# A change to a kernel

A Trainium2 kernel in raw Bass. Each change is traced through the code before it is run; then its result is given, and at the end why.

## The inputs

From the reference program:

~~~python
D_MODEL = 1024
BATCH = 1
SEQ = 256
DEPTH = 2
N_MIXERS = 4
GROUP_WIDTH = D_MODEL // N_MIXERS
HEADS = 4
HEAD_DIM = GROUP_WIDTH // HEADS
CONV_WIDTH = 3
SGU_CHUNK = 128
GLA_KEY_DIM = HEAD_DIM // 2
GLA_GATE_RANK = 16
GLA_GATE_NORMALIZER = 16.0
LA_CHUNK = 16
D_FF = 2816
N_EXPERTS = 8
TOP_K = 2
D_FF_EXPERT = 3584
N_MOD = 6
N_DENSE_LAYERS = (DEPTH + 1) // 2
N_MOE_LAYERS = DEPTH // 2
EPS = 1e-6
PROJ_SIZES = (
    GROUP_WIDTH, GROUP_WIDTH, GROUP_WIDTH,
    GROUP_WIDTH, GROUP_WIDTH,
    HEADS * GLA_KEY_DIM, HEADS * GLA_KEY_DIM, GROUP_WIDTH,
    GLA_GATE_RANK, GROUP_WIDTH,
    GROUP_WIDTH, GROUP_WIDTH, GROUP_WIDTH, GROUP_WIDTH,
)
IN_PROJ_WIDTH = sum(PROJ_SIZES)
N_EVEN = (DEPTH + 1) // 2
N_ODD = DEPTH // 2
RMS_EPS = 1e-6
GDN_HEADS = 4
GDN_DK = 128
GDN_DV = 128
GDN_QK_W = GDN_HEADS * GDN_DK
GDN_V_W = GDN_HEADS * GDN_DV
GDN_CONV = 4
GDN_CHUNK = 64
POOL_WINDOWS = (2, 4, 8, 16)
POOL_GROUPS = len(POOL_WINDOWS)
POOL_GROUP_W = 128
ATT_DH = 128
def setup_inputs(seed=0):
    out = dict(first_inputs(seed))
    for name, value in second_inputs(seed + 1).items():
        if name != "x":
            out[name + "_2"] = value
    return out
def setup_inputs(seed=0):
    import zlib
    import numpy as np
    out = dict(_drawn_inputs(seed))
    spreads = {}
    factors = {'norm_mix_g': 2.978,
     'norm_ffn_g': 3.814,
     'final_norm_g': 2.713,
     'sgu_norm_g': 8.0,
     'sgu_b': 8.0,
     'gla_b_gate': 6.918,
     'gla_norm_g': 8.0,
     'hgrn_lower_bounds': 5.284,
     'hgrn_norm_g': 8.0,
     'ada_b_2': 3.76,
     'norm_mix_2': 8.0,
     'norm_ffn_2': 6.972,
     'gdn_norm_2': 8.0,
     'pool_scale_2': 2.834,
     'att_q_norm_2': 8.0,
     'att_k_norm_2': 21.583,
     'ffn_conv_b_2': 26.535}
    for name, (base, spread) in spreads.items():
        noise = np.random.default_rng([zlib.crc32(name.encode()), seed]).standard_normal(out[name].shape)
        drawn = base * np.exp(spread * noise) if base else spread * noise
        out[name] = jnp.asarray(drawn.astype(out[name].dtype))
    for name, factor in factors.items():
        out[name] = (out[name] * factor).astype(out[name].dtype)
    return out
~~~

## The kernel

This version passes the check below. Parts that the changes do not touch are left out, as marked.

~~~python
from contextlib import ExitStack
import concourse.bass as bass
import numpy as np
from concourse import mybir
F32 = mybir.dt.float32
F32R = mybir.dt.float32r
ALU = mybir.AluOpType
ACT = mybir.ActivationFunctionType
AX = mybir.AxisListType.X
P = 128
D = 1024
KD = D // P
T = 256
NT = T // P
EPS = 1e-6
SLOT = 2048
COLS = 256
RING = 6
MODS = 6 * KD
MOD_SLOTS = MODS * P // COLS
MOD_LEAD = 2 * KD * P // COLS
MOD_GROUP = 3
MOD_WIDE = SLOT
MOD_BLOCKS = MODS * P // MOD_WIDE
D_FF = 2816
D_FFE = 3584
EXPERTS = 8
DENSE_CHUNKS = D_FF // COLS
EXPERT_CHUNKS = D_FFE // COLS
# ... lines 30 to 35 left out
ATT_GROUPS = 3
# ... lines 37 to 46 left out
class Steps:
    def __init__(self, sem, names):
        self.sem, self.names, self.count = sem, names.split(), 0
    def step(self, name):
        assert self.names[self.count % len(self.names)] == name, (name, self.names[self.count % len(self.names)])
        self.count += 1
        return self.sem, 1
    def at(self, name, use):
        return self.sem, use * len(self.names) + self.names.index(name) + 1
# ... lines 56 to 62 left out
    at, place = 0, {}
# ... lines 64 to 115 left out
    at, out = 0, {}
# ... lines 117 to 120 left out
def build_program(nc, x_in, params_in, consts_in, stream_in, out, plan=PLAN):
# ... lines 122 to 126 left out
    with ExitStack() as ctx:
        def sb(name, shape):
            return ctx.enter_context(nc.sbuf_tensor(name, shape, F32))
        def sem(name):
            return ctx.enter_context(nc.semaphore(name))
        def steps(name, names):
            return Steps(sem(name), names)
        work_n = 16888
        down_high = ctx.enter_context(nc.sbuf_tensor("down_high", [P, D], F32R))
# ... lines 136 to 153 left out
        flag = ctx.enter_context(nc.sbuf_tensor("flag", [P, 1], mybir.dt.int32))
# ... lines 155 to 164 left out
        def bank(i, a=0, b=512):
            return banks[i][:, a:b] if i < 6 else pair[:, 512 * (i - 6) + a:512 * (i - 6) + b]
        def const(name):
            a, n = const_at[name]
            return consts[:, a:a + n]
# ... lines 170 to 174 left out
        def take(n):
            taken[0] += n
            assert taken[0] <= work_n, taken[0]
            return work[:, taken[0] - n:taken[0]]
# ... lines 179 to 207 left out
        used = [taken[0]]
        taken[0] = 0
        logits = take(NT * 8).rearrange("p (t e) -> p t e", t=NT)
        rk_gt = take(64).rearrange("p (a b) -> p a b", a=8)
        rk_eq = take(64).rearrange("p (a b) -> p a b", a=8)
        rank = take(NT * 8).rearrange("p (t e) -> p t e", t=NT)
        top = take(NT)
# ... lines 215 to 227 stand in the diff
        up_high = [rounded["hT"][:, :, :].rearrange("p k t -> p (k t)"), pflat_r[:, 2560:2560 + SLOT]]
        expert_out = pflat[:, 1024:2048]
        pick = pflat[:, 2048:2048 + NT * P].rearrange("p (t m) -> p t m", t=NT)
        put_back = pflat[:, 2304:2304 + T]
        taken[0] = 0
        qkv = take(12 * T).rearrange("p (n t) -> p n t", n=12)
# ... lines 234 to 237 left out
        spread = take(2 * 8 * P).rearrange("p (a n m) -> p a n m", a=2, n=8)
# ... lines 239 to 248 left out
        X = pflat[:, 0:1024].rearrange("p (t n) -> p t n", t=NT)
# ... lines 250 to 271 left out
        mod_ring = work[:, mod_at:mod_at + MOD_GROUP * SLOT].rearrange("p (b n) -> p b n", b=MOD_GROUP)
        mod_acc = work[:, work_n - MODS * P:work_n].rearrange("p (b n) -> p b n", b=MOD_BLOCKS)
# ... lines 274 to 280 left out
        weights_here = [sem(f"weights_here{i}") for i in range(RING)]
        weights_used = sem("weights_used")
        x_here, params_here, consts_here, stored = sem("x_here"), sem("params_here"), sem("consts_here"), sem("stored")
        cond_act = steps("cond_act", "cond")
        mod_here = [sem(f"mod_here{b}") for b in range(MOD_GROUP)]
        lead_here = [sem(f"lead_here{k}") for k in range(KD)]
        mod_part = sem("mod_part")
        mod_zero = steps("mod_zero", "zero")
# ... lines 289 to 292 left out
        ffn_out = sem("ffn_out")
# ... lines 294 to 297 left out
        ffn_half = sem("ffn_half")
        high_act = steps("high_act", "h")
        low_pool = steps("low_pool", "h")
        split_high = sem("split_high")
        split_low = sem("split_low")
        ffn_mid = sem("ffn_mid")
        ffn_silu = sem("ffn_silu")
        ffn_hid = sem("ffn_hid")
        ffn_conv = sem("ffn_conv")
        zero_pool = steps("zero_pool", "zero")
        lb_vec = steps("lb_vec", "max d sum inv lb om")
        lb_act = steps("lb_act", "exp")
# ... lines 310 to 313 left out
        hgrn_vec = steps("hgrn_vec", "add sig f key run dist ku")
        v_pool = steps("v_pool", "vg0 vg1 vh0 vh1")
        la_pe = steps("la_pe", " ".join(f"{n}{m}" for m in "gh" for n in ("tr", "sa", "sb", "u0", "u1", "o", "ms")))
        la_act = steps("la_act", " ".join(f"{n}{m}" for m in "gh" for n in ("ku", "osq", "root")))
        la_vec = steps("la_vec", " ".join(f"{n}{m}" for m in "gh" for n in (
            ["sa", "sb"] + [f"st{c}" for c in range(1, NCH)] + ["rn", "on", "y"])))
        sgu_pool = steps("sgu_pool", "w")
        sgu_act = steps("sgu_act", "sq root")
# ... lines 322 to 331 stand in the diff
            passes.append(dict(
# ... lines 333 to 338 stand in the diff
                tokens=sem(f"moe_tokens{r}"),
                up_high=sem(f"moe_up_high{r}"),
                up_low=sem(f"moe_up_low{r}"),
                down_high=sem(f"moe_down_high{r}"),
                down_low=sem(f"moe_down_low{r}"),
                hid_low=sem(f"moe_hid_low{r}"),
                silu=sem(f"moe_silu{r}"),
                hid=sem(f"moe_hid{r}"),
                turned=sem(f"moe_turned{r}"),
                hid_t=sem(f"moe_hid_t{r}"),
                outs=sem(f"moe_outs{r}"),
                scattered=sem(f"moe_scattered{r}"),
                added=sem(f"moe_added{r}")))
# ... lines 352 to 376 left out
        SPLITS = 2 * (DENSE_CHUNKS - 1)
# ... lines 378 to 405 left out
        def cond_of(m):
            return cond[:, 0 if plan[m].startswith("first") else 1, :]
# ... lines 408 to 441 left out
        def is_first(e, c=0):
            return isinstance(e, int) and e == 0 and c in (0, 1)
        def is_last(e, c=EXPERT_CHUNKS - 1):
            return isinstance(e, int) and e == EXPERTS - 1 and c == EXPERT_CHUNKS - 1
        def more_tokens(eng):
            eng.wait_ge(*moe_vec.at("flag", 0))
# ... lines 448 to 493 left out
        def _(pool):
            def first_mixers(l):
# ... lines 496 to 501 left out
                else:
                    pool.wait_ge(mod_part, KD)
                for buf in (gq, gqe, hq, hqe):
                    last = pool.memset(buf, 0.0)
                last.then_inc(*zero_pool.step("zero"))
# ... lines 507 to 524 left out
            def even_mixers(n):
# ... lines 526 to 550 left out
                last.then_inc(*gdn_pool.step("ident"))
            def feed_forward(n):
                first, before = place[f"ffn{n}"] + 2, dense_before[n] * SPLITS
# ... lines 554 to 556 left out
                def low(r, q):
                    at = (first + r // 2 * 3 + r % 2) % RING
                    pool.wait_ge(split_high, q + (before + 1))
                    pool.tensor_tensor(ring_r[:, at, :], ring[:, at, :], f32(w_high[r]), ALU.subtract)\
                        .then_inc(split_low, 1)
# ... lines 562 to 572 left out
        def _(act):
# ... lines 574 to 582 left out
            act.activation(lbw[:, 1:3, :], lbw[:, 1:3, :], ACT.Exp).then_inc(*lb_act.step("exp"))
            def norm(n, which):
# ... lines 585 to 591 left out
                act.wait_ge(*norm_pe.at("sum", u))
# ... lines 593 to 601 left out
            def load_modulation(m, group, blocks=range(MOD_GROUP)):
                act.wait_ge(mod_part, group * MOD_GROUP + (parts_before(m) - MOD_GROUP + blocks[-1] + 1))
# ... lines 604 to 620 left out
            def first_mixers(l):
                n = firsts[l]
                act.wait_ge(*glow_pe.at("glow", l))
                act.activation(glow[0:16, :], bank(4, 0, T)[0:16, :], ACT.Copy).then_inc(*gla_act.step("glow"))
# ... lines 625 to 652 left out
                for m in "gh":
                    w = 2 * P if m == "g" else 4 * P
                    act.wait_ge(*la_pe.at("tr" + m, l))
                    act.activation(ku_tok[:, 0:w], bank(5, 0, w), ACT.Copy).then_inc(*la_act.step("ku" + m))
# ... lines 657 to 660 left out
                       .then_inc(*la_act.step("root" + m))
            def router(n):
                act.wait_ge(*moe_pe.at("turned", 0))
                for b in range(4):
                    last = act.activation(h_tok[:, b // 2, b % 2 * 512:b % 2 * 512 + 512], bank(b), ACT.Copy)
                last.then_inc(*moe_act.step("turned"))
                act.wait_ge(*moe_vec.at("neg", 0))
# ... lines 668 to 680 stand in the diff
                    act.wait_ge(m["gathered"], e + 1)
                    for b in range(2):
                        act.activation(gathered_high[:, 4 * b:4 * b + 4, :],
                                       bank(6 + b).rearrange("p (k m) -> p k m", k=4), ACT.Copy)\
                           .then_inc(m["tokens_high"], 1)
                def high(half, s, e, i, free):
                    act.wait_ge(m["here"][(moe_first + s + half) % RING],
                                e * (16 * EXPERT_ROUNDS) + i * 16 + 16 * ((base + s + half) // RING + 1))
                    if free is not None:
                        act.wait_ge(m["used"], free + half)
                    act.activation(up_high[half], ring[:, (moe_first + s + half) % RING, :], ACT.Copy)\
# ... lines 692 to 704 left out
                def visit(e):
                    def step(i, u, c):
                        g = e * EXPERT_CHUNKS + i * 2 + u
                        if c in MOD_LOADS and r == 0 and next_layer < len(plan):
                            load_modulation(next_layer, e, [MOD_LOADS.index(c)])
                        two_on = not (isinstance(e, int) and e == EXPERTS - 1 and c in (EXPERT_CHUNKS - 2, EXPERT_CHUNKS - 1))
                        act.wait_ge(m["turned"], g + 1)
                        if not is_first(e, c):
# ... lines 713 to 718 stand in the diff
                            silu(g + 1, 1 - u, is_first(e, c) and c == 0, g * 3 + (base + 4))
                        if c == EXPERT_CHUNKS - 2 and not is_last(e):
                            evacuate_tokens(e + 1)
                        if two_on:
                            high(1, 3 * u + 5, e, i, g * 3 + (base + 3))
                        if not is_last(e, c):
                            high_down(3 * u + (5 if is_last(e, c + 1 if isinstance(c, int) else 0) else 7), e, i,
                                      g * 3 + (base + 5))
                        if c == EXPERT_CHUNKS - 1:
                            act.wait_ge(m["used"], base + 3 * MOE_CHUNKS if is_last(e) else g * 3 + (base + 5))
                            if not is_first(e):
                                act.wait_ge(m["scattered"], 2 * e)
                            for b in range(2):
# ... lines 732 to 740 stand in the diff
                high_down(4, 0, 0, None)
                each_expert(act, visit)
            def even_mixers(n):
                act.wait_ge(*gdn_vec.at("aabs", 0))
                act.activation(beta.rearrange("p (t h) -> p t h", t=NT), ab[:, :, 0:4], ACT.Exp, scale=-1.0)
                act.activation(anex, param("gdn_a_log_2"), ACT.Exp)
# ... lines 747 to 774 left out
                for l in range(LEVELS):
                    for t in range(NT):
                        act.wait_ge(*gdn_pe.at(f"y{l}{t}", 0))
                        act.activation(Y[:, t, :], bank(t), ACT.Copy).then_inc(*gdn_act.step(f"y{l}{t}"))
                act.wait_ge(*gdn_pe.at("v0", 0))
                act.activation(vnew[:, 0, :], bank(0), ACT.Copy).then_inc(*gdn_act.step("vn0"))
                act.wait_ge(*gdn_pe.at("w", 0))
                act.activation(wTn, bank(1), ACT.Copy, scale=-1.0).then_inc(*gdn_act.step("w"))
                act.wait_ge(*gdn_pe.at("s1", 0))
                act.activation(S1, bank(2), ACT.Copy).then_inc(*gdn_act.step("S1"))
                act.wait_ge(*gdn_pe.at("v1", 0))
                act.activation(vnew[:, 1, :], bank(3), ACT.Copy).then_inc(*gdn_act.step("vn1"))
# ... lines 787 to 798 left out
            def odd_mixers(n):
                def unit_exp(u):
                    w = ATT_GROUPS * (u % 2 + 1) * P
                    act.wait_ge(*att_vec["neg"].at("neg", u))
                    if u >= 2:
                        act.wait_ge(*att_pe["turned"].at("turned", u - 2))
                    act.activation(prob[:, u % 2, 0:w], logit[:, u % 2, 0:w], ACT.Exp, bias=neg_q[:, u:u + 1],
                                   accum_out=sum_q[:, u:u + 1]).then_inc(*att_act["exp"].step("exp"))
                def unit_turned(u):
                    blocks = ATT_GROUPS * (u % 2 + 1)
                    act.wait_ge(*att_pe["turned"].at("turned", u))
# ... lines 810 to 817 left out
                    last.then_inc(*att_act["turned"].step("turned"))
# ... lines 819 to 852 left out
            def feed_forward(n, kind):
# ... lines 854 to 867 left out
                act.activation(h_high[:, :, :], hT[:, :, :], ACT.Copy).then_inc(*high_act.step("h"))
# ... lines 869 to 913 left out
        def _(pe):
            def mm(o, a, b, start=True, stop=True):
                return pe.matmul(o, lhsT=a, rhs=b, start=start, stop=stop, skip_group_check=True)
# ... lines 917 to 953 left out
            def norm(n, which):
# ... lines 955 to 958 left out
                last.then_inc(*norm_pe.step("sum"))
            def normed(n, which, k):
                pe.wait_ge(*shift_act.at(f"h{k}", 2 * n + which))
            def la(l, m, between):
# ... lines 963 to 989 left out
                for tt in range(NT):
# ... lines 991 to 993 left out
                    for b in range(4):
                        if m == "g":
                            last = mm(bank(b), ku_tok[:, tt * P:tt * P + P], v_chunks[:, b * 512:b * 512 + 512])
                        else:
                            f, half = b // 2, b % 2
# ... lines 999 to 1020 left out
                mm(bank(4), const("half_ones"), osq).then_inc(*la_pe.step("ms" + m))
# ... lines 1022 to 1050 left out
            def even_mixers(n):
# ... lines 1052 to 1060 left out
                pe.wait_ge(*gdn_vec.at("spread", 0))
# ... lines 1062 to 1092 left out
                pe.wait_ge(*gdn_pool.at("ident", 0))
# ... lines 1094 to 1138 left out
                mm(bank(5), const("ones"), gosq[:, 512:1024]).then_inc(*gdn_pe.step("ms"))
# ... lines 1140 to 1146 left out
            def odd_mixers(n):
                first = place[f"in{n}"]
                def mean_square(q):
# ... lines 1150 to 1152 left out
                    mm(bank(2), const("ones"), qsq[:, q % 2, :]).then_inc(*att_pe["ms"].step("ms"))
# ... lines 1154 to 1166 left out
                def turn(u):
                    pe.wait_ge(*att_vec["prob"].at("prob", u))
                    if u:
                        pe.wait_ge(*att_act["turned"].at("turned", u - 1))
# ... lines 1171 to 1173 left out
                    last.then_inc(*att_pe["turned"].step("turned"))
                def values_of(u):
                    hp, h, qt = u // 4, u // 2 % 2, u % 2
                    pe.wait_ge(*att_act["turned"].at("turned", u))
# ... lines 1178 to 1181 left out
                    blocks = ATT_GROUPS * (qt + 1)
# ... lines 1183 to 1212 left out
            def router(n):
# ... lines 1214 to 1219 left out
                last.then_inc(*moe_pe.step("logits"))
                for tt in range(NT):
                    for k in range(KD):
                        a = k % 4 * P
                        last = pe.transpose(bank(2 * tt + k // 4, a, a + P), hT[:, k, tt * P:tt * P + P],
                                            const("ident"))
                last.then_inc(*moe_pe.step("turned"))
# ... lines 1227 to 1245 stand in the diff
                    pe.wait_ge(m["picks"], e + 1)
                    if isinstance(e, int) and e == 0:
# ... lines 1248 to 1254 stand in the diff
                        for tt in range(NT):
                            last = mm(pair[:, k * P:k * P + P], h_tok[:, tt, k * P:k * P + P], pick[:, tt, :],
                                      tt == 0, tt == 1)
                    last.then_inc(m["gathered"], 1)
                def up(half, s, g, u):
                    pe.wait_ge(m["up_low"], 2 * g + (half + 1))
                    low, high = (w.rearrange("p (k n) -> p k n", k=4)
                                 for w in (ring_r[:, (moe_first + s + half) % RING, :], up_high[half]))
                    for k in range(4):
                        d = 4 * half + k
                        mm(bank(2 + u), gathered_high[:, d, :], high[:, k, :], half == 0 and k == 0, False)
                        mm(bank(2 + u), gathered_high[:, d, :], low[:, k, :], False, False)
                        last = mm(bank(2 + u), gathered_low[:, d, :], high[:, k, :], False, half == 1 and k == 3)
                    last.then_inc(m["used"], 1)
                def scatter(e, half):
                    if half == 0:
                        pe.wait_ge(m["outs"], e + 1)
                        pe.wait_ge(m["backs"], e + 1)
# ... lines 1273 to 1276 left out
                    for q in range(4):
                        d = 4 * half + q
                        last = mm(pair[:, q * T:q * T + T], expert_out[:, d * P:d * P + P], put_back)
                    last.then_inc(m["scattered"], 1)
                def visit(e):
                    def step(i, u, c):
                        g = e * EXPERT_CHUNKS + i * 2 + u
                        if c == EXPERT_CHUNKS - 2 and not is_last(e):
                            gather(e + 1)
                        if not is_last(e, c):
                            if c == EXPERT_CHUNKS - 1:
                                pe.wait_ge(m["tokens"], 2 * e + 3)
                            if not (is_first(e, c) and c == 0):
                                pe.wait_ge(m["hid"], g)
                            up(0, 3 * u + 2, g + 1, 1 - u)
# ... lines 1292 to 1300 stand in the diff
                                pe.wait_ge(m["tokens"], 2 * e + 4)
                            up(1, 3 * u + 2, g + 1, 1 - u)
                        s = 3 * u + (2 if is_last(e, c) else 4)
                        at = (moe_first + s) % RING
                        pe.wait_ge(m["down_low"], g + 1)
                        pe.wait_ge(m["hid_low"], g + 1)
                        if c == 0 and not is_first(e):
                            pe.wait_ge(m["outs"], e)
                        hid_high, hid_low = ff_hid_r[:, u, 0:P], ff_hid_r[:, 2 + u, 0:P]
                        for b in range(2):
                            high, low = down_high[:, b * 512:b * 512 + 512], ring_r[:, at, b * 512:b * 512 + 512]
                            mm(bank(b), hid_high, high, c == 0, False)
                            mm(bank(b), hid_high, low, False, False)
                            mm(bank(b), hid_low, high, False, False)
                        for b in range(2):
                            last = mm(bank(b), ff_hid[:, u, P:T], ring[:, at, D + b * 512:D + b * 512 + 512],
                                      False, c == EXPERT_CHUNKS - 1)
                        last.then_inc(m["used"], 1)
                        if c in (0, 1) and not is_first(e):
                            scatter(e - 1, c)
# ... lines 1321 to 1395 left out
            pe.wait_ge(mod_part, KD)
            sum_modulation(5, lead_acc, 0, 2 * KD).then_inc(*mod_lead_pe.step("s"))
            for n, kind in enumerate(plan):
                if n:
                    pe.wait_ge(mod_part, parts_before(n + 1))
# ... lines 1401 to 1424 left out
        def _(dve):
            def tt(o, a, b, op):
                return dve.tensor_tensor(o, a, b, op)
            def ts(o, a, s1, s2, op0, op1):
                return dve.tensor_scalar(o, a, s1, s2, op0, op1)
            def stt(o, a, s, b, op0, op1):
                return dve.scalar_tensor_tensor(o, a, s, b, op0, op1)
            def lead_parts():
                for k in range(KD):
                    dve.wait_ge(lead_here[k], 16)
                    if k == 0:
                        last = ts(lead_acc, lead_ring[:, 0, :], cond_of(0)[:, 0:1], None, ALU.mult, ALU.bypass)
                    else:
                        dve.wait_ge(mod_part, k)
                        last = stt(lead_acc, lead_ring[:, k, :], cond_of(0)[:, k:k + 1], lead_acc, ALU.mult, ALU.add)
                    last.then_inc(mod_part, 1)
# ... lines 1441 to 1450 stand in the diff
            def modulation_lead(m):
                a = m * MODS
                dve.wait_ge(*mod_lead_pe.at("s", m))
                tt(mod[:, a:a + 2 * KD], bank(5, 0, 2 * KD), param("b_mod")[:, a:a + 2 * KD], ALU.add)\
                    .then_inc(*mod_lead.step("m"))
            def modulation_rest(m):
# ... lines 1457 to 1461 left out
                tt(mod[:, a:b], bank(7, 0, b - a), param("b_mod")[:, a:b], ALU.add).then_inc(*mod_rest.step("m"))
# ... lines 1463 to 1480 left out
            def lower_bounds():
# ... lines 1482 to 1486 left out
                dve.wait_ge(*lb_act.at("exp", 0))
                tt(lbw[:, 3, :], lbw[:, 1, :], lbw[:, 2, :], ALU.add).then_inc(*lb_vec.step("sum"))
                dve.wait_ge(*lb_vec.at("sum", 0))
                dve.reciprocal(lbw[:, 4, :], lbw[:, 3, :]).then_inc(*lb_vec.step("inv"))
                dve.wait_ge(*lb_vec.at("inv", 0))
# ... lines 1492 to 1495 left out
                ts(lbs[:, 1, 1, :], lbs[:, 1, 0, :], -1.0, 1.0, ALU.mult, ALU.add).then_inc(*lb_vec.step("om"))
                dve.wait_ge(*lb_vec.at("om", 0))
            def running(vec, l, run, log, dist, w):
# ... lines 1499 to 1505 left out
                tt(d[1], c[:, :, LA - 1:LA].to_broadcast(shape), c, ALU.subtract).then_inc(*vec.step("dist"))
# ... lines 1507 to 1543 left out
            def first_mixers(l):
# ... lines 1545 to 1548 left out
                ts(gz, bank(5, 0, T), param("gla_b_gate", LAYER[plan[firsts[l]]], 2), None, ALU.add, ALU.bypass).then_inc(*gla_vec.step("z"))
                dve.wait_ge(*gla_vec.at("z", l))
                stt(gt, gz, -1.0, gz, ALU.mult, ALU.max).then_inc(*gla_vec.step("abs"))
                dve.wait_ge(*hgrn_act.at("e", l))
                ts(hz, hz, 1.0, None, ALU.add, ALU.bypass).then_inc(*hgrn_vec.step("add"))
                dve.wait_ge(*hgrn_vec.at("add", l))
# ... lines 1555 to 1561 left out
                ts(hkey, hf, -1.0, 1.0, ALU.mult, ALU.add).then_inc(*hgrn_vec.step("key"))
                dve.wait_ge(*gla_act.at("ln", l))
                stt(gz, gz, 0.0, gt, ALU.min, ALU.subtract).then_inc(*gla_vec.step("min"))
# ... lines 1565 to 1568 left out
                dve.wait_ge(*zero_pool.at("zero", l))
# ... lines 1570 to 1586 left out
                dve.tensor_reduce(sgu_s[:, 0:2], proj[:, SV, :, :], AX, ALU.add).then_inc(*sgu_vec.step("sum"))
                dve.wait_ge(*sgu_vec.at("sum", l))
                ts(sgu_s[:, 0:2], sgu_s[:, 0:2], 1.0 / T, None, ALU.mult, ALU.bypass).then_inc(*sgu_vec.step("mu"))
# ... lines 1590 to 1617 left out
                tt(cv.rearrange("p v (t i) -> p v t i", t=2), bank(6).rearrange("p (v t i) -> p v t i", v=2, t=2),
                   bias, ALU.add).then_inc(*sgu_vec.step("mix"))
# ... lines 1620 to 1623 left out
            def router(n):
                dve.wait_ge(*moe_pe.at("logits", 0))
                dve.tensor_copy(logits, bank(4, 0, 16).rearrange("p (t e) -> p t e", t=NT))\
                   .then_inc(*moe_vec.step("copy"))
                dve.wait_ge(*moe_vec.at("copy", 0))
                dve.tensor_reduce(top, logits, AX, ALU.max).then_inc(*moe_vec.step("max"))
                dve.wait_ge(*moe_vec.at("max", 0))
                ts(top, top, -1.0, None, ALU.mult, ALU.bypass).then_inc(*moe_vec.step("neg"))
                lower = const("lower_expert").rearrange("p (a b) -> p a b", a=8)
                for t in range(NT):
                    mine = logits[:, t, :].unsqueeze(2).to_broadcast([P, 8, 8])
                    other = logits[:, t, :].unsqueeze(1).to_broadcast([P, 8, 8])
                    tt(rk_gt, other, mine, ALU.is_gt).then_inc(*moe_vec.step(f"gt{t}"))
                    tt(rk_eq, other, mine, ALU.is_equal).then_inc(*moe_vec.step(f"eq{t}"))
                    dve.wait_ge(*moe_vec.at(f"eq{t}", 0))
                    tt(rk_eq, rk_eq, lower, ALU.mult).then_inc(*moe_vec.step(f"low{t}"))
                    dve.wait_ge(*moe_vec.at(f"low{t}", 0))
                    tt(rk_gt, rk_gt, rk_eq, ALU.add).then_inc(*moe_vec.step(f"sum{t}"))
                    dve.wait_ge(*moe_vec.at(f"sum{t}", 0))
                    dve.tensor_reduce(rank[:, t, :], rk_gt, AX, ALU.add).then_inc(*moe_vec.step(f"rk{t}"))
# ... lines 1644 to 1649 stand in the diff
                dve.tensor_reduce(den, comb, AX, ALU.add).then_inc(*moe_vec.step("den"))
                dve.wait_ge(*moe_vec.at("den", 0))
                dve.reciprocal(den, den).then_inc(*moe_vec.step("inv"))
# ... lines 1653 to 1671 stand in the diff
                def one_hot(e):
                    if not (isinstance(e, int) and e == 0):
                        dve.wait_ge(m["gathered"], e)
                    for t in range(NT):
                        last = ts(pick[:, t, :], column, spot[:, t, bass.ds(e, 1)], None,
                                  ALU.is_equal, ALU.bypass)
                    last.then_inc(m["picks"], 1)
                def low(half, s, g):
                    at = (moe_first + s + half) % RING
                    dve.wait_ge(m["up_high"], 2 * g + (half + 1))
                    tt(ring_r[:, at, :], ring[:, at, :], f32(up_high[half]), ALU.subtract).then_inc(m["up_low"], 1)
# ... lines 1683 to 1687 left out
                def hidden_low(g, u):
                    dve.wait_ge(m["hid_t"], g + 1)
                    tt(ff_hid_r[:, 2 + u, 0:P], bank(4 + u, 0, P), f32(ff_hid_r[:, u, 0:P]), ALU.subtract)\
                        .then_inc(m["hid_low"], 1)
# ... lines 1692 to 1696 left out
                def hidden(g, u, free):
                    dve.wait_ge(m["silu"], g + 1)
                    if not free:
                        dve.wait_ge(m["turned"], g - 1)
                    tt(ff_mid[:, u, :], bank(2 + u, T, 2 * T), ff_silu[:, u, :], ALU.mult).then_inc(m["hid"], 1)
                def add(e, half):
                    dve.wait_ge(m["scattered"], 2 * e + (1 + half))
# ... lines 1704 to 1708 left out
                def visit(e):
                    def step(i, u, c):
                        g = e * EXPERT_CHUNKS + i * 2 + u
                        two_on = not (isinstance(e, int) and e == EXPERTS - 1 and c in (EXPERT_CHUNKS - 2, EXPERT_CHUNKS - 1))
                        hidden_low(g, u)
                        if two_on:
                            low(0, 3 * u + 5, g + 2)
                        if not is_last(e, c):
                            hidden(g + 1, 1 - u, is_first(e, c) and c == 0)
                        if c == EXPERT_CHUNKS - 2 and not is_last(e):
                            tokens_low(e + 1)
                        if two_on:
                            low(1, 3 * u + 5, g + 2)
                        if not is_last(e, c):
                            low_down(3 * u + (5 if is_last(e, c + 1 if isinstance(c, int) else 0) else 7), g + 1)
                        if c in MOD_SUMS and r == 0 and next_layer < len(plan):
                            mod_parts(next_layer, e, [MOD_SUMS.index(c)])
                        if c in (0, 1) and not is_first(e):
                            add(e - 1, c)
# ... lines 1728 to 1750 stand in the diff
                add(EXPERTS - 1, 0)
                add(EXPERTS - 1, 1)
            def even_mixers(n):
                v = gdn_vec
                hh = [P, NT, HEADS]
                def th(a):
                    return a.rearrange("p (t h) -> p t h", t=NT)
# ... lines 1758 to 1762 left out
                tt(abt[:, :, 4:8], ab[:, :, 4:8], param("gdn_dt_bias_2").unsqueeze(1).to_broadcast(hh), ALU.add)\
                    .then_inc(*v.step("adt"))
                after("adt")
                stt(abt[:, :, 0:4], abt[:, :, 4:8], -1.0, abt[:, :, 4:8], ALU.mult, ALU.max).then_inc(*v.step("aabs"))
                dve.wait_ge(*gdn_act.at("e", 0))
                ts(beta, beta, 1.0, None, ALU.add, ALU.bypass).then_inc(*v.step("b1"))
# ... lines 1769 to 1771 left out
                stt(th(gdec), abt[:, :, 4:8], 0.0, abt[:, :, 0:4], ALU.max, ALU.add).then_inc(*v.step("sp"))
# ... lines 1773 to 1777 left out
                dve.tensor_copy(spread[:, 1, :, :], beta.unsqueeze(2).to_broadcast([P, 8, P]))\
                   .then_inc(*v.step("spread"))
# ... lines 1780 to 1790 left out
                tt(d3, d3, const("upto").unsqueeze(1).to_broadcast([P, 8, P]), ALU.mult).then_inc(*v.step("dm"))
# ... lines 1792 to 1830 left out
                dve.wait_ge(*gdn_pool.at("ident", 0))
                levels = const("levels").rearrange("p (l c) -> p l c", l=LEVELS)
                for l in range(LEVELS):
                    for t in range(NT):
                        after("lp1")
                        tt(MT[:, t, :].rearrange("p (h c) -> p h c", h=4), LT[:, t, :].rearrange("p (h c) -> p h c", h=4),
                           levels[:, l, :].unsqueeze(1).to_broadcast([P, 4, P]), ALU.mult).then_inc(*v.step(f"m{l}{t}"))
# ... lines 1838 to 1851 left out
            def odd_mixers(n):
# ... lines 1853 to 1865 left out
                def softmax(u, part):
# ... lines 1867 to 1879 left out
                    else:
                        dve.wait_ge(*att_act["exp"].at("exp", u))
                        dve.reciprocal(inv_q[:, u:u + 1], sum_q[:, u:u + 1]).then_inc(*att_vec["inv"].step("inv"))
                        dve.wait_ge(*att_vec["inv"].at("inv", u))
# ... lines 1884 to 1892 left out
            def out_update(n):
                g = mod_columns(n, 2)
                dve.wait_ge(*mod_rest.at("m", n))
                for s in range(4):
                    dve.wait_ge(weights_used, place[f"out{n}"] + s + 1)
                    for t in range(2):
                        d = 2 * s + t
                        stt(xT[:, d, :], bank(s, t * T, t * T + T), g[:, d:d + 1], xT[:, d, :],
                            ALU.mult, ALU.add).then_inc(*x_vec.step(f"x{d}"))
            def feed_forward(n, kind):
# ... lines 1903 to 1948 left out
                for d in range(KD):
                    if d < 6:
                        dve.wait_ge(ffn_out, 3 * sum(k != "first1" for k in plan[:n]) + d // 2 + 1)
                    else:
                        dve.wait_ge(weights_used, first + 3 * chunks)
                    stt(xT[:, d, :], bank(d // 2, d % 2 * T, d % 2 * T + T), g[:, d:d + 1], xT[:, d, :],
                        ALU.mult, ALU.add).then_inc(*x_vec.step(f"x{d}"))
# ... lines 1956 to 1959 left out
            for n, kind in enumerate(plan):
# ... lines 1961 to 1976 left out
                if kind == "first1":
# ... lines 1978 to 1981 left out
                    dve.wait_ge(passes[0]["added"], 2 * EXPERTS)
                    dve.tensor_copy(den, top).then_inc(x_vec.sem, KD)
# ... lines 1984 to 2008 left out
        at = place[f"in{n}"]
# ... lines 2010 to 2027 left out
        at = place[f"ffn{n}"]
# ... lines 2029 to 2049 left out
def lay_params(a, plan):
    def rows(v):
# ... lines 2052 to 2056 left out
    both = range(2)
# ... lines 2058 to 2101 left out
~~~

## The check

Each version is built for the chip and then run in the instruction-level simulator with its race detector on. The run must end, and the outputs must be finite and agree with the reference within bounds. A version can fail by a data race, a semaphore race, a deadlock, NaN or inf, wrong values, a read of memory that it has not written, or a refusal by the build. The simulator fills memory that was never written with NaN and refuses most reads of bytes that still belong to an earlier tile. The race detector takes semaphore waits and drains, with what follows from them, as order. Queue order serves between TensorE's matmuls and transposes, except in the row-tile case below; on another engine it does not order a compute instruction's write after an earlier compute instruction's read, whatever the distance. It also counts as data races, when nothing orders them, two engines on one PSUM bank and 32-partition quadrant, reads included; two matmuls from different row tiles of one tiling mode into one bank and quadrant; and two Pool instructions in which different Q7 cores both read or both write the same 16 partitions, the cores being counted from each operand's start partition. A wait on an engine's compute instruction covers its earlier compute instructions. Most reads of SBUF or PSUM bytes last written under another tensor's name are refused, padding included.

## Change 1, to the kernel above

~~~diff
--- before.py
+++ after.py
@@ -215,13 +215,10 @@
         den = take(NT)
         comb = take(NT * 8).rearrange("p (t e) -> p t e", t=NT)
         spot = take(NT * 8).rearrange("p (t e) -> p t e", t=NT)
-        comb_row = take(EXPERTS * T).rearrange("p (e t) -> p e t", e=EXPERTS)
-        spot_row = take(EXPERTS * T).rearrange("p (e t) -> p e t", e=EXPERTS)
-        column, partition = take(P), take(1)
+        column = take(P)
+        back_pick = take(NT * P).rearrange("p (t m) -> p t m", t=NT)
         most = take(1)
         moe_n = taken[0]
-        comb_b = take(EXPERTS * NT * P).rearrange("p (e t m) -> p e t m", e=EXPERTS, t=NT)
-        spot_b = take(EXPERTS * NT * P).rearrange("p (e t m) -> p e t m", e=EXPERTS, t=NT)
         h_tok = yT[:, :, :].rearrange("p k t -> p (k t)").rearrange("p (t d) -> p t d", t=NT)
         gathered_high = pflat_r[:, 0:KD * P].rearrange("p (k m) -> p k m", k=KD)
         gathered_low = pflat_r[:, 4608:4608 + KD * P].rearrange("p (k m) -> p k m", k=KD)
@@ -322,10 +319,10 @@
         sgu_vec = steps("sgu_vec", "sum mu d rs vn mix y")
         sgu_pe = steps("sgu_pe", "mix")
         conv_vec = steps("conv_vec", "cv c0 c1 c2 y")
-        moe_pe = steps("moe_pe", "logits turned spots rows")
-        moe_act = steps("moe_act", "turned exp rows")
+        moe_pe = steps("moe_pe", "logits turned spots")
+        moe_act = steps("moe_act", "turned exp")
         moe_vec = steps("moe_vec", "copy max neg " + " ".join(f"gt{t} eq{t} low{t} sum{t} rk{t}" for t in range(NT)) +
-                        " sel pick den inv w spots spot most flag spread")
+                        " sel spots spot most flag pick den inv w")
         again_here = [sem(f"again_here{i}") for i in range(RING)]
         passes = []
         for r, (here, used) in enumerate(((weights_here, weights_used), (again_here, sem("again_used")))):
@@ -333,6 +330,7 @@
                 here=here, used=used,
                 lower=steps(f"moe_lower{r}", "s"),
                 picks=sem(f"moe_picks{r}"),
+                back_picks=sem(f"moe_back_picks{r}"),
                 backs=sem(f"moe_backs{r}"),
                 gathered=sem(f"moe_gathered{r}"),
                 tokens_high=sem(f"moe_tokens_high{r}"),
@@ -668,13 +666,6 @@
                 for tt in range(NT):
                     last = act.activation(comb[:, tt, :], logits[:, tt, :], ACT.Exp, bias=top[:, tt:tt + 1])
                 last.then_inc(*moe_act.step("exp"))
-                act.wait_ge(*moe_pe.at("rows", 0))
-                for b in range(4):
-                    act.activation(comb_row[:, 2 * b:2 * b + 2, :], bank(b).rearrange("p (e t) -> p e t", e=2),
-                                   ACT.Copy)
-                    last = act.activation(spot_row[:, 2 * b:2 * b + 2, :],
-                                          bank(4 + b).rearrange("p (e t) -> p e t", e=2), ACT.Copy)
-                last.then_inc(*moe_act.step("rows"))
             def experts(r):
                 m, base, next_layer = passes[r], (moe_first, 0)[r], plan.index("first1") + 1
                 def evacuate_tokens(e):
@@ -713,6 +704,10 @@
                             act.wait_ge(m["used"], g * 3 + (base - 1))
                         act.activation(ff_hid_r[:, u, 0:P], bank(4 + u, 0, P), ACT.Copy)
                         act.activation(ff_hid[:, u, P:T], bank(4 + u, P, T), ACT.Copy).then_inc(m["hid_t"], 1)
+                        if c == EXPERT_CHUNKS - 1:
+                            if not is_first(e):
+                                act.wait_ge(m["scattered"], 2 * e)
+                            act.activation(put_back, bank(4 + u, T, 2 * T), ACT.Copy).then_inc(m["backs"], 1)
                         if two_on:
                             high(0, 3 * u + 5, e, i, g * 3 + (base + 3))
                         if not is_last(e, c):
@@ -732,9 +727,9 @@
                                 last = act.activation(expert_out[:, b * 512:b * 512 + 512], bank(b), ACT.Copy)
                             last.then_inc(m["outs"], 1)
                     every_chunk(step)
-                evacuate_tokens(0)
                 for half in range(2):
                     high(half, 0, 0, 0, None)
+                evacuate_tokens(0)
                 for half in range(2):
                     high(half, 2, 0, 0, base + 1)
                 silu(0, 0, True, base + 2)
@@ -1227,19 +1222,10 @@
                 pe.wait_ge(*moe_vec.at("sel", 0))
                 mm(bank(5, 0, 8), const("before"), rank[:, 0, :])
                 mm(bank(5, P, 2 * P), const("ones"), const("before"))
-                mm(bank(5, 24, 25), const("before"), const("ones")[:, 0:1])
                 for a, first in ((8, "before"), (16, "ones")):
                     mm(bank(5, a, a + 8), const("ones"), rank[:, 0, :], True, False)
                     last = mm(bank(5, a, a + 8), const(first), rank[:, 1, :], False, True)
                 last.then_inc(*moe_pe.step("spots"))
-                pe.wait_ge(*moe_vec.at("spread", 0))
-                pe.wait_ge(*moe_act.at("turned", 0))
-                for e in range(EXPERTS):
-                    for tt in range(NT):
-                        a = e % 2 * T + tt * P
-                        mm(bank(e // 2, a, a + P), comb_b[:, e, tt, :], const("ident"))
-                        last = mm(bank(4 + e // 2, a, a + P), spot_b[:, e, tt, :], const("ident"))
-                last.then_inc(*moe_pe.step("rows"))
             def experts(r):
                 m, base = passes[r], (moe_first, 0)[r]
                 def gather(e):
@@ -1248,7 +1234,7 @@
                         if r:
                             pe.wait_ge(passes[0]["added"], 2 * EXPERTS)
                         else:
-                            pe.wait_ge(*moe_act.at("rows", 0))
+                            pe.wait_ge(*moe_act.at("turned", 0))
                     elif not (isinstance(e, int) and e == 1):
                         pe.wait_ge(m["added"], 2 * e - 2)
                     for k in range(KD):
@@ -1292,9 +1278,16 @@
                         pe.wait_ge(m["hid"], g + 1)
                         if not is_first(e, c):
                             pe.wait_ge(m["hid_low"], g - 1)
+                        if c == 1 and not is_first(e):
+                            pe.wait_ge(m["backs"], e)
                         for j in range(2):
                             last = pe.transpose(bank(4 + u, j * P, j * P + P), ff_mid[:, u, j * P:j * P + P],
                                                 const("ident"))
+                        if c == EXPERT_CHUNKS - 1:
+                            pe.wait_ge(m["back_picks"], e + 1)
+                            for j in range(NT):
+                                last = pe.transpose(bank(4 + u, T + j * P, T + j * P + P), back_pick[:, j, :],
+                                                    const("ident"))
                         last.then_inc(m["turned"], 1)
                         if not is_last(e, c):
                             if c == EXPERT_CHUNKS - 1:
@@ -1441,10 +1434,14 @@
             def mod_start(m):
                 dve.memset(mod_acc, 0.0).then_inc(*mod_zero.step("zero"))
             def mod_parts(m, group, blocks):
-                if blocks[0] == 0:
-                    dve.wait_ge(*mod_zero.at("zero", m - 1))
+                if blocks[0] == 0 and plan[m - 1] != "first1":
+                    dve.wait_ge(*mod_zero.at("zero", sum(k != "first1" for k in plan[:m - 1])))
                 for b in blocks:
                     dve.wait_ge(mod_here[b], group * 16 + 16 * (KD * (m - 1) + 1))
+                    if isinstance(group, int) and group == 0:
+                        ts(mod_acc[:, b, :], mod_ring[:, b, :], cond_of(m)[:, 0:1], None, ALU.mult, ALU.bypass)\
+                            .then_inc(mod_part, 1)
+                        continue
                     dve.wait_ge(mod_part, group * MOD_GROUP + (parts_before(m) - MOD_GROUP + b + 1))
                     stt(mod_acc[:, b, :], mod_ring[:, b, :], cond_of(m)[:, bass.ds(group, 1)], mod_acc[:, b, :],
                         ALU.mult, ALU.add).then_inc(mod_part, 1)
@@ -1644,6 +1641,16 @@
                     dve.wait_ge(*moe_vec.at(f"rk{t}", 0))
                 ts(rank, rank, 2.0, None, ALU.is_lt, ALU.bypass).then_inc(*moe_vec.step("sel"))
                 dve.wait_ge(*moe_vec.at("sel", 0))
+                dve.wait_ge(*moe_pe.at("spots", 0))
+                dve.tensor_copy(column, bank(5, P, 2 * P))
+                stt(spot, bank(5, 0, 16).rearrange("p (t e) -> p t e", t=NT), 1.0, rank, ALU.add, ALU.mult)\
+                    .then_inc(*moe_vec.step("spots"))
+                dve.wait_ge(*moe_vec.at("spots", 0))
+                ts(spot, spot, -1.0, None, ALU.add, ALU.bypass).then_inc(*moe_vec.step("spot"))
+                dve.tensor_reduce(most, bank(5, 16, 24), AX, ALU.max).then_inc(*moe_vec.step("most"))
+                dve.wait_ge(*moe_vec.at("most", 0))
+                ts(flag[:, :], most, float(P), None, ALU.is_gt, ALU.bypass).then_inc(*moe_vec.step("flag"))
+            def combine_weights():
                 dve.wait_ge(*moe_act.at("exp", 0))
                 tt(comb, comb, rank, ALU.mult).then_inc(*moe_vec.step("pick"))
                 dve.wait_ge(*moe_vec.at("pick", 0))
@@ -1653,19 +1660,6 @@
                 dve.wait_ge(*moe_vec.at("inv", 0))
                 tt(comb, comb, den.unsqueeze(2).to_broadcast([P, NT, 8]), ALU.mult).then_inc(*moe_vec.step("w"))
                 dve.wait_ge(*moe_vec.at("w", 0))
-                dve.wait_ge(*moe_pe.at("spots", 0))
-                dve.tensor_copy(column, bank(5, P, 2 * P))
-                dve.tensor_copy(partition, bank(5, 24, 25))
-                stt(spot, bank(5, 0, 16).rearrange("p (t e) -> p t e", t=NT), 1.0, rank, ALU.add, ALU.mult)\
-                    .then_inc(*moe_vec.step("spots"))
-                dve.wait_ge(*moe_vec.at("spots", 0))
-                ts(spot, spot, -1.0, None, ALU.add, ALU.bypass).then_inc(*moe_vec.step("spot"))
-                dve.tensor_reduce(most, bank(5, 16, 24), AX, ALU.max).then_inc(*moe_vec.step("most"))
-                dve.wait_ge(*moe_vec.at("most", 0))
-                ts(flag[:, :], most, float(P), None, ALU.is_gt, ALU.bypass).then_inc(*moe_vec.step("flag"))
-                dve.tensor_copy(spot_b, spot.rearrange("p t e -> p e t").unsqueeze(3).to_broadcast([P, 8, NT, P]))
-                dve.tensor_copy(comb_b, comb.rearrange("p t e -> p e t").unsqueeze(3).to_broadcast([P, 8, NT, P]))\
-                   .then_inc(*moe_vec.step("spread"))
             def experts(r):
                 m, next_layer = passes[r], plan.index("first1") + 1
                 gate = mod_columns(plan.index("first1"), 5)
@@ -1728,23 +1722,24 @@
                         if c == 1:
                             if not is_last(e):
                                 one_hot(e + 1)
-                            stt(put_back, spot_row[:, bass.ds(e, 1), :].rearrange("p a t -> p (a t)"),
-                                partition, comb_row[:, bass.ds(e, 1), :].rearrange("p a t -> p (a t)"),
-                                ALU.is_equal, ALU.mult).then_inc(m["backs"], 1)
+                            if not is_first(e):
+                                dve.wait_ge(m["backs"], e)
+                            for t in range(NT):
+                                last = ts(back_pick[:, t, :], column, spot[:, t, bass.ds(e, 1)],
+                                          comb[:, t, bass.ds(e, 1)], ALU.is_equal, ALU.mult)
+                            last.then_inc(m["back_picks"], 1)
                     every_chunk(step)
                 if r:
-                    ts(spot, spot, -float(P), None, ALU.add, ALU.bypass)
-                    ts(spot_row, spot_row, -float(P), None, ALU.add, ALU.bypass).then_inc(*m["lower"].step("s"))
+                    ts(spot, spot, -float(P), None, ALU.add, ALU.bypass).then_inc(*m["lower"].step("s"))
                     dve.wait_ge(*m["lower"].at("s", 0))
-                else:
-                    dve.wait_ge(*moe_act.at("rows", 0))
-                    if next_layer < len(plan):
-                        mod_start(next_layer)
                 one_hot(0)
+                for half in range(2):
+                    low(half, 0, 0)
                 tokens_low(0)
-                for g in range(2):
-                    for half in range(2):
-                        low(half, 2 * g, g)
+                if not r:
+                    combine_weights()
+                for half in range(2):
+                    low(half, 2, 1)
                 hidden(0, 0, True)
                 low_down(4, 0)
                 each_expert(dve, visit)
~~~

### Trace

1. The hunks, in diff order.
 - Work layout: `comb_row`, `spot_row`, `partition`, `comb_b`, `spot_b` go; `back_pick` (2·128 columns) arrives.
 - Step names: `rows` leaves `moe_pe` and `moe_act`; `moe_vec` becomes `sel spots spot most flag pick den inv w`.
 - A semaphore `back_picks` is added to each pass.
 - ACT router: the row copies go.
 - ACT visit: at c = 13 a copy of `bank(4 + u, T, 2 * T)` to `put_back`, incrementing `backs`.
 - ACT prologue: `high(half, 0, ...)` moves ahead of `evacuate_tokens(0)`.
 - PE router: the partition matmul and the row matmuls go; `gather(0)` waits for `turned`.
 - PE visit: a wait on `backs` at c = 1, and two transposes of `back_pick` into bank 4+u at c = 13.
 - DVE modulation: group 0 multiplies instead of accumulating.
 - DVE router and experts: spots are computed first, `combine_weights` later, `back_pick` at c = 1, and the prologue is reordered.

2. Layout. `take` loses 2·2048 columns plus one and, after `moe_n`, 2·2048 more, and gains 256. Space shrinks. `back_pick` is written by DVE `ts(back_pick[:, t, :], column, ...)` and read by PE only after `back_picks` reaches e+1, so its bytes are written first.

3. Step order. After `sel`, DVE issues `spots`, `spot`, `most`, `flag`, then in `combine_weights` `pick`, `den`, `inv`, `w`. This equals the list, so the assertion in `step` holds. The wait on `most` covers the earlier `spot` and `column` writes, hence `one_hot(0)` reads finished data. `dve.wait_ge(*moe_vec.at("w", 0))` ends `combine_weights`, before any `back_pick`.

4. Router banks. `gather(0)` writes banks 6 and 7 from `h_tok`, ready at ACT `turned`. The first `up` writes bank 2, which ACT read for `h_tok`; the `gather(0)` wait on `turned` covers this. DVE reads of bank 5 (`column`, `spot`, `most`) precede its later work; PE first writes bank 5 at c = 1 after a `hid` wait on later DVE instructions. These close.

5. Prologue. ACT runs `high(0)`, `high(1)`, then `evacuate_tokens(0)`; DVE runs `one_hot(0)`, two `low`, `tokens_low(0)`. PE needs `picks`, produced by `one_hot(0)` before DVE waits on ACT. ACT `high(half, 2, ...)` waits on `used` from the first `up`, which needs `up_low` from DVE's first two lows, and the tokens. No cycle appears. For r = 1 the early `high` overwrites `up_high`; the last visit of pass 0 on ACT waited for `base + 3 * MOE_CHUNKS`, so PE's readers have ended.

6. Modulation. With e = 0 an integer, group 0 writes `mod_acc` with a plain multiply, so no zero is needed. After `first1` no `mod_start` runs in `experts`, and the zero wait is skipped with it. In other layers the zero index counts plan entries before m−1 that are not `first1`, which is the number of earlier `mod_start` calls if each other kind makes one. The callers are left out; no fault is shown here.

7. Counts over experts. `EXPERT_CHUNKS` is 14. For e = 0, c = 1: DVE writes `back_pick` with no wait and `back_picks` becomes 1. At c = 13, g = 13, u = 1: PE waits for `back_picks` 1, transposes to bank 5 columns 256..511, and `turned` becomes 14. ACT copies and `backs` becomes 1. `scatter(0, 0)` at e = 1, c = 0 waits for `backs` 1. For e = 3, c = 1, DVE waits for `backs` 3 before overwriting `back_pick`, so PE's reads are over. At c = 13 ACT waits for `scattered` 6, which `scatter(2, 1)` gave at c = 1. For e = 7, `backs` becomes 8, as a final `scatter(7, ...)` needs. No deadlock.

8. Can PE overwrite bank 5 before ACT has copied `put_back`? The next write to bank 5 is at c = 1 of the next expert, g = 14e+1. `if c == 1 and not is_first(e): pe.wait_ge(m["backs"], e)` stands before it. That closes. The write at c = 0 goes to bank 4.

9. Do two engines read bank 5 at once? At c = 13 ACT issues:
 `act.activation(ff_hid[:, u, P:T], bank(4 + u, P, T), ACT.Copy).then_inc(m["hid_t"], 1)`
 then `act.activation(put_back, bank(4 + u, T, 2 * T), ACT.Copy).then_inc(m["backs"], 1)`.
 DVE's visit begins with `hidden_low(g, u)`: `dve.wait_ge(m["hid_t"], g + 1)`, then `tt(ff_hid_r[:, 2 + u, 0:P], bank(4 + u, 0, P), ...)`.
 For e = 0, g = 13: `hid_t` reaches 14 when the second ACT copy completes. From there DVE may read bank 5 columns 0..127, and ACT may read bank 5 columns 256..511.

10. Is there an order between those two? `put_back` first: DVE would need a wait on `backs` or on something later of ACT's ahead of `hidden_low`, but its only printed wait on `backs` comes at c = 1 of the next expert, and its waits for ACT's later `up_high` and `silu` increments stand behind `hidden_low`. `hidden_low` first: ACT would need `hid_low` or something later, but between `hid_t` and the `put_back` copy stands only `scattered` 2e, absent for e = 0, and for later e met by PE's c = 1 work, 12 chunks earlier. So neither order holds. Both cover all 128 partitions of one 2 KiB bank. The Trainium skill's PSUM page states that two engines on the same bank and quadrant collide, ScalarE read with VectorE read and disjoint columns included.

11. Remaining operands. `ts` with two [P, 1] fp32 scalars, `spot` and `comb`, is legal, since both share a dtype. The 256 added columns exactly fill bank 5. `put_back` is written from ACT in SBUF at 2304..2559, below `up_high[1]` at 2560.

12. Weighing. Waits, counts, values and space close. The unordered pair in bank 5 remains: the same release, `hid_t`, sets DVE's subtraction free just as ACT goes on to its new copy. It occurs at the last chunk of expert 0 and at each later expert. The forecast is a data race reported as a PSUM bank conflict between ACT and DVE.

Verdict before the run: it fails with a data race (chance of passing: 5 in 100).

### Result

The version failed with a data race.

~~~text
PsumBankConflict: PSUM bank conflict (core 0): DVE READ(bank5) and the earlier Activation READ(bank5) both use PSUM bank 5, partitions 0-31, and nothing orders them: the earlier instruction is Activation instruction #325 and engine DVE is only synchronized with Activation instructions through #324.
Prior Instruction I-1128 : ACT Activation out=[dt.float32@proj_set+2304:[[6144, 128], [1, 256]]] in=[dt.float32@bank5_set+256:[[512, 128], [1, 256]], 0, 1, 0] func=ActivationFunctionType.Copy  update:S[moe_backs0]++1
Current Instruction I-11306 : DVE TensorTensor wait:S[moe_hid_t0]>=14 out=[dt.float32r@ff_hid_rounded_set+768:[[1024, 128], [1, 128]]] in=[dt.float32@bank5_set:[[512, 128], [1, 128]], dt.float32@ff_hid_rounded_set+256:[[1024, 128], [1, 128]]] op=AluOpType.subtract  update:S[moe_hid_low0]++1
~~~

## Trying a fix

Steps 9 and 10 found this: Activation #325, the `put_back` copy (`moe_backs0`), follows the copy that raises `moe_hid_t0` to 14, so DVE's I-11306 is synchronized only through #324. The repair must put both bank 5 copies behind `hid_t`; copying `put_back` first does so.

~~~diff
--- before.py
+++ after.py
@@ -704,9 +704,9 @@
                             act.wait_ge(m["used"], g * 3 + (base - 1))
                         act.activation(ff_hid_r[:, u, 0:P], bank(4 + u, 0, P), ACT.Copy)
-                        act.activation(ff_hid[:, u, P:T], bank(4 + u, P, T), ACT.Copy).then_inc(m["hid_t"], 1)
                         if c == EXPERT_CHUNKS - 1:
                             if not is_first(e):
                                 act.wait_ge(m["scattered"], 2 * e)
                             act.activation(put_back, bank(4 + u, T, 2 * T), ACT.Copy).then_inc(m["backs"], 1)
+                        act.activation(ff_hid[:, u, P:T], bank(4 + u, P, T), ACT.Copy).then_inc(m["hid_t"], 1)
                         if two_on:
                             high(0, 3 * u + 5, e, i, g * 3 + (base + 3))
~~~

The instruction that raises `hid_t` now comes after the `put_back` copy, so DVE's wait covers every ACT read of bank 5 for that chunk, in both passes. No count or space changes. The `scattered` wait now stands before `hid_t`, but PE meets it at c = 1 of the same expert, so no cycle forms. The remaining risk is a second fault that this early stop hid, perhaps in the modulation or pass-boundary changes. Chance of passing: 88 in 100.

The patched version passed the check.

The run confirms that with ACT's `put_back` copy ahead of the increment of `hid_t`, no race remains that the check reports; the patched version was not run on a chip. The patch cures the fault and keeps the whole change. The sentence "The repair must put both bank 5 copies behind `hid_t`" was wrong in its count and too strict: at c = 13 ACT reads bank 5 three times, and the patch puts the increment of `hid_t` on the last of those reads. A DVE wait on `backs` reaching e+1 ahead of `hidden_low` at c = 13 would also order the two reads; that form was not run. It gives up the early release: at c = 13 `hid_t`, and so `hidden_low`, now also waits for that copy and its `scattered` wait. The modulation and pass-boundary hunks passed along with the rest, but no run tested them alone.

## Why change 1 failed

The rule is the check's own: two engines on one PSUM bank and 32-partition quadrant need an order, reads included, disjoint columns no excuse. Before the change, ACT's only two reads of bank 4+u for a chunk stood at or before the increment of `hid_t`, so DVE's one wait covered them.

The Trainium skill's PSUM page reports error 1004 and mostly wrong data for ScalarE-read against VectorE-read on one bank and quadrant, so on a chip the run would be expected to end with that error and wrong data when the two overlap; it was not run there.

The trace in hindsight. Steps 9 and 10 decided it, and they hold: they name the two reads, their bank, the shared release and the absence of either order.

Step 6 rested on left-out callers, as it said. The patched version keeps those modulation lines, the router order and the `backs` counts, so this check gives no objection to them.

To carry over. When a change adds an ACT read of a PSUM bank after the increment that releases DVE to read the same bank, look for a wait that orders the two reads, even at disjoint columns.
